# A change to a kernel

A Trainium2 kernel in Tile. Each change is traced through the code before it is run; then its result is given, and at the end why.

## The inputs

From the reference program:

~~~python
D_MODEL = 1024
BATCH = 1
SEQ = 512
DEPTH = 2
N_ATTN_HEADS = 8
HEAD_DIM = D_MODEL // 16
ATTN_DIM = N_ATTN_HEADS * HEAD_DIM
Q_BLOCK = 128
FORGET_BIAS_MEAN = 3.0
POOL_WINDOWS = (2, 4, 8, 16)
N_POOL_GROUPS = len(POOL_WINDOWS)
POOL_GROUP_DIM = D_MODEL // 8
POOL_DIM = N_POOL_GROUPS * POOL_GROUP_DIM
EVEN_IN_DIM = 3 * ATTN_DIM + N_ATTN_HEADS + POOL_DIM
EVEN_MIX_DIM = ATTN_DIM + POOL_DIM
CONV_DIM = D_MODEL
CONV_WIDTH = 31
D_FF = 2816
FFN_CONV_WIDTH = 3
EPS = 1e-6
N_EVEN = (DEPTH + 1) // 2
N_ODD = DEPTH // 2
kernel_name = "fox_pool_conformer_convffn_hybrid"
_drawn_inputs = setup_inputs
def setup_inputs(seed: int = 0) -> dict:
    key = jax.random.key(seed)
    ks = jax.random.split(key, 24)
    nrm = lambda k, shape, s: jax.random.normal(k, shape, jnp.float32) * s
    d = D_MODEL
    return {
        "x": nrm(ks[0], (BATCH, SEQ, d), 1.0),
        "even_norm_g": 1.0 + nrm(ks[1], (N_EVEN, d), 0.05),
        "even_w_in": nrm(ks[2], (N_EVEN, d, EVEN_IN_DIM), d ** -0.5),
        "even_b_f": FORGET_BIAS_MEAN + nrm(ks[3], (N_EVEN, N_ATTN_HEADS), 0.5),
        "even_q_norm_g": 1.0 + nrm(ks[4], (N_EVEN, HEAD_DIM), 0.05),
        "even_k_norm_g": 1.0 + nrm(ks[5], (N_EVEN, HEAD_DIM), 0.05),
        "even_w_pool": nrm(ks[6], (N_EVEN, N_POOL_GROUPS, POOL_GROUP_DIM, POOL_GROUP_DIM), POOL_GROUP_DIM ** -0.5),
        "even_pool_scale": 1.0 + nrm(ks[7], (N_EVEN, POOL_DIM), 0.1),
        "even_w_out": nrm(ks[8], (N_EVEN, EVEN_MIX_DIM, d), EVEN_MIX_DIM ** -0.5),
        "odd_norm_g": 1.0 + nrm(ks[9], (N_ODD, d), 0.05),
        "odd_w_pw1": nrm(ks[10], (N_ODD, d, 2 * CONV_DIM), d ** -0.5),
        "odd_dw_w": nrm(ks[11], (N_ODD, CONV_WIDTH, CONV_DIM), CONV_WIDTH ** -0.5),
        "odd_dw_b": nrm(ks[12], (N_ODD, CONV_DIM), 0.02),
        "odd_ln_g": 1.0 + nrm(ks[13], (N_ODD, CONV_DIM), 0.05),
        "odd_ln_b": nrm(ks[14], (N_ODD, CONV_DIM), 0.02),
        "odd_w_pw2": nrm(ks[15], (N_ODD, CONV_DIM, d), CONV_DIM ** -0.5),
        "ffn_norm_g": 1.0 + nrm(ks[16], (DEPTH, d), 0.05),
        "ffn_w_up": nrm(ks[17], (DEPTH, d, 2 * D_FF), d ** -0.5),
        "ffn_conv_w": nrm(ks[18], (DEPTH, FFN_CONV_WIDTH, 2 * D_FF), FFN_CONV_WIDTH ** -0.5),
        "ffn_conv_b": nrm(ks[19], (DEPTH, 2 * D_FF), 0.02),
        "ffn_w_down": nrm(ks[20], (DEPTH, D_FF, d), D_FF ** -0.5),
    }
def setup_inputs(seed=0):
    import zlib
    import numpy as np
    out = dict(_drawn_inputs(seed))
    spreads = {}
    factors = {'even_q_norm_g': 6.48,
     'even_k_norm_g': 5.615,
     'odd_dw_b': 3.219,
     'odd_ln_b': 6.405,
     'ffn_conv_b': 3.261}
    for name, (base, spread) in spreads.items():
        noise = np.random.default_rng([zlib.crc32(name.encode()), seed]).standard_normal(out[name].shape)
        drawn = base * np.exp(spread * noise) if base else spread * noise
        out[name] = __import__('jax').numpy.asarray(drawn.astype(out[name].dtype))
    for name, factor in factors.items():
        out[name] = (out[name] * factor).astype(out[name].dtype)
    return out
~~~

## The kernel

This version passes the check below.

~~~python
import itertools
import math
from contextlib import ExitStack
import concourse.bass as bass
import concourse.tile as tile
from concourse import mybir
from concourse._compat import with_exitstack
from concourse.masks import make_identity
F32 = mybir.dt.float32
F32R = mybir.dt.float32r
AF = mybir.ActivationFunctionType
ALU = mybir.AluOpType
AX = mybir.AxisListType
P = 128
T = 512
D = 1024
KT = D // P
H = 8
HD = 64
TC = T // 32
NPAIR = H // 2
QB = T // P
DFF = 2816
FT = DFF // P
CW = 31
ENGINES = {"pe": mybir.EngineType.PE, "v": mybir.EngineType.DVE, "s": mybir.EngineType.Activation,
           "g": mybir.EngineType.Pool, "sp": mybir.EngineType.SP}
WINDOWS = (2, 4, 8, 16)
PAD = 16
EPS = 1e-6
MASKED = -1e30
_COLS = (
    ("even_g", KT), ("q_g", 1), ("k_g", 1), ("b_f", 1), ("head", H), ("rows", 6),
    ("inv_pos", PAD), ("pool_scale", 4), ("odd_g", KT), ("ffn_g", 2 * KT), ("dw_b", KT), ("ln_g", KT), ("ln_b", KT), ("dw_w", KT * CW),
    ("cv_w", 2 * 2 * FT * 3), ("cv_b", 2 * 2 * FT),
)
COL, _n = {}, 0
for _name, _w in _COLS:
    COL[_name] = _n
    _n += _w
NCOL = _n
FIRST = COL["odd_g"]
class Plan:
    def __init__(self, free, slots):
        self.free, self.tasks = dict(free), []
        self.slots = {k: [min(free.values())] * n for k, n in slots.items()}
    def add(self, engine, cost, key, fn, *after, lag=0.0, take=(), give=()):
        self.tasks.append((engine, cost, key, fn, after, lag, take, give))
        return len(self.tasks) - 1
    def issue(self):
        n = len(self.tasks)
        into, left, then = [min(self.free.values())] * n, [0] * n, [[] for _ in range(n)]
        for t, task in enumerate(self.tasks):
            for d in task[4]:
                left[t] += 1
                then[d].append(t)
        ready = [t for t in range(n) if left[t] == 0]
        while ready:
            can = []
            for t in ready:
                engine, _, key, _, _, _, take, _ = self.tasks[t]
                if all(self.slots[k] for k in take):
                    at = [into[t]] + [min(self.slots[k]) for k in take]
                    can.append((key, max(at + [self.free.get(engine, at[0])]), t))
            first = min(at for _, at, _ in can)
            _, at, t = min(c for c in can if c[1] <= first + 0.15)
            engine, cost, _, fn, _, lag, take, give = self.tasks[t]
            for k in take:
                self.slots[k].remove(min(self.slots[k]))
            for k in give:
                self.slots[k].append(at + cost)
            self.free[engine] = at + cost
            ready.remove(t)
            for d in then[t]:
                left[d] -= 1
                into[d] = max(into[d], at + cost + lag)
                if left[d] == 0:
                    ready.append(d)
            if fn is not None:
                fn()
@with_exitstack
def hybrid_trunk(ctx: ExitStack, tc: tile.TileContext, x, prm, w_qk, w_v, w_f, w_u, w_pool,
                 w_out, w_pw1, w_dw, w_pw2, w_up, w_down, out):
    nc = tc.nc
    V, S, G, PE = nc.vector, nc.scalar, nc.gpsimd, nc.tensor
    cst = ctx.enter_context(tc.tile_pool(name="cst", bufs=1))
    per = ctx.enter_context(tc.tile_pool(name="per", bufs=1))
    wp = ctx.enter_context(tc.tile_pool(name="wp", bufs=3))
    ps = ctx.enter_context(tc.tile_pool(name="ps", bufs=1, space=bass.MemoryType.PSUM))
    BANKS = {"ps": 3, "s": 4, "o": 1}
    def bank(tag="ps"):
        return ps.tile([P, T], F32, tag=tag, name="bank", bufs=BANKS[tag])
    turn = itertools.cycle(["ps", "s", "ps", "s", "ps", "s", "s", "o"])
    pt = cst.tile([P, NCOL], F32, name="pt")
    res = {"x": per.tile([P, KT, T], F32, tag="x", name="xr")}
    def col(name, i=0, n=1):
        c = COL[name] + i
        return pt[:, c:c + n]
    ones_m = cst.tile([P, P], F32, name="ones_m")
    V.memset(ones_m, 1.0 / D)
    eps = cst.tile([P, 1], F32, name="eps")
    V.memset(eps, EPS)
    warm = cst.tile([P, 1], F32, name="warm")
    S.activation(out=warm, in_=eps, func=AF.Copy)
    ident = cst.tile([P, P], F32, name="ident")
    make_identity(nc, ident)
    def load_raw(src, shape):
        raw = wp.tile([P, *shape], F32, tag="wr", name="raw", bufs=3)
        nc.sync.dma_start(out=raw, in_=src)
        return raw
    def w_high(raw, shape):
        wh = wp.tile([P, *shape], F32R, tag="wh", name="wh", bufs=3)
        S.activation(out=wh, in_=raw, func=AF.Copy)
        return wh
    def w_low(raw, wh, shape, on=V):
        wl = wp.tile([P, *shape], F32R, tag="wl", name="wl", bufs=3)
        on.tensor_tensor(out=wl, in0=raw, in1=wh.bitcast(F32), op=ALU.subtract)
        return wl
    def load_parts(raw, shape, on=V):
        wh = w_high(raw, shape)
        return wh, w_low(raw, wh, shape, on)
    def load(src, shape, on=V):
        return load_parts(load_raw(src, shape), shape, on)
    def products(acc, terms, first=True, last=True):
        n = len(terms)
        for i, (ah, al, bh, bl) in enumerate(terms):
            PE.matmul(acc, lhsT=ah, rhs=bh, start=(first and i == 0), stop=False)
            PE.matmul(acc, lhsT=ah, rhs=bl, start=False, stop=False)
            PE.matmul(acc, lhsT=al, rhs=bh, start=False, stop=(last and i == n - 1))
    def split(src, h, l, g=None):
        if g is None:
            S.activation(out=h, in_=src, func=AF.Copy)
            V.tensor_tensor(out=l, in0=src, in1=h.bitcast(F32), op=ALU.subtract)
        else:
            S.activation(out=h, in_=src, func=AF.Identity, scale=g)
            V.scalar_tensor_tensor(out=l, in0=src, scalar=g, in1=h.bitcast(F32),
                                   op0=ALU.mult, op1=ALU.subtract)
    def fold(src, pool):
        t = pool.tile([P, TC, 32], F32, tag="tt", name="fold")
        V.transpose(out=t.rearrange("p a b -> p (a b)"), in_=src)
        return t[:, :, 0:1]
    def unfold(dst, src):
        V.transpose(out=dst.rearrange("p (a b) -> p a b", b=32), in_=src.to_broadcast([P, TC, 32]))
    def inv_sqrt(src, pool, n=TC):
        r = pool.tile([P, 2 * TC, 1], F32, tag="r16", name="r16", bufs=2)[:, 0:n]
        S.activation(out=r, in_=src, func=AF.Sqrt, bias=eps)
        V.reciprocal(out=r, in_=r)
        return r
    class Normed:
        def __init__(self, gname, goff, tmp):
            self.g, self.goff, self.tmp = gname, goff, tmp
            self.h = per.tile([P, KT, T], F32R, tag="xh", name="xh")
            self.l = per.tile([P, KT, T], F32R, tag="xl", name="xl")
            self.s = per.tile([P, T], F32, tag="ssum", name="ssum")
            self.r = per.tile([P, T], F32, tag="rstd", name="rstd")
        def add(self, k):
            split(res["x"][:, k], self.h[:, k], self.l[:, k], col(self.g, self.goff + k))
            if k == 0:
                S.activation(out=self.s, in_=res["x"][:, k], func=AF.Square)
            else:
                sq = self.tmp.tile([P, T], F32, tag="tt", name="sq")
                S.activation(out=sq, in_=res["x"][:, k], func=AF.Square)
                V.tensor_tensor(out=self.s, in0=self.s, in1=sq, op=ALU.add)
        def finish(self):
            ms = bank("o")
            PE.matmul(ms, lhsT=ones_m, rhs=self.s, start=True, stop=True)
            m16 = fold(ms, self.tmp)
            r16 = inv_sqrt(m16, self.tmp)
            unfold(self.r, r16)
            return m16, r16
    def residual(acc, n, nxt):
        xn = res["x"][:, n]
        V.tensor_tensor(out=xn, in0=acc, in1=xn, op=ALU.add)
        if nxt is None:
            nc.sync.dma_start(out=out[:, n], in_=xn)
        else:
            nxt.add(n)
    own = [slice(0, HD), slice(HD, P)]
    def even_layer(next_norm):
        with tc.tile_pool(name="att", bufs=1) as at, tc.tile_pool(name="att2", bufs=2) as a2, \
                tc.tile_pool(name="att4", bufs=4) as a4:
            idle = bank("o")
            for _ in range(11):
                PE.matmul(idle[:, 0:P], lhsT=ones_m, rhs=ones_m, start=True, stop=True)
            nc.sync.dma_start(out=pt[:, :FIRST], in_=prm[:, :FIRST])
            first_w = (w_f, w_qk[4], w_qk[0])
            raws = [wp.tile([P, KT, P], F32, tag="wr", name="raw", bufs=3) for _ in first_w]
            parts = [(wp.tile([P, KT, P], F32R, tag="wh", name="wh", bufs=3),
                      wp.tile([P, KT, P], F32R, tag="wl", name="wl", bufs=3)) for _ in first_w]
            K2 = KT // 2
            nrm = Normed("even_g", 0, a4)
            accs0 = [bank() for _ in first_w]
            nc.sync.dma_start(out=res["x"][:, 0], in_=x[:, 0])
            for k0 in (0, K2):
                half = slice(k0, k0 + K2)
                for raw, w in zip(raws, first_w):
                    nc.sync.dma_start(out=raw[:, half], in_=w[:, half])
                for k in range(k0 + 1, min(k0 + K2 + 1, KT)):
                    nc.sync.dma_start(out=res["x"][:, k], in_=x[:, k])
            nc.sync.dma_start(out=pt[:, FIRST:], in_=prm[:, FIRST:])
            for k in range(KT):
                nrm.add(k)
                if k % K2 == 0:
                    half = slice(k, k + K2)
                    for raw, (wh, wl) in zip(raws, parts):
                        S.activation(out=wh[:, half], in_=raw[:, half], func=AF.Copy)
                        V.tensor_tensor(out=wl[:, half], in0=raw[:, half],
                                        in1=wh[:, half].bitcast(F32), op=ALU.subtract)
                for acc, (wh, wl) in zip(accs0, parts):
                    products(acc, [(wh[:, k], wl[:, k], nrm.h[:, k], nrm.l[:, k])],
                             first=(k == 0), last=(k == KT - 1))
            def steps(acc, wh, wl):
                for k in range(KT):
                    products(acc, [(wh[:, k], wl[:, k], nrm.h[:, k], nrm.l[:, k])],
                             first=(k == 0), last=(k == KT - 1))
                    yield
            def project(wh, wl):
                acc = bank()
                for _ in steps(acc, wh, wl):
                    pass
                return acc
            m16, r16 = nrm.finish()
            eps_x = at.tile([P, TC, 1], F32, name="eps_x")
            V.tensor_scalar(out=eps_x, in0=m16, scalar1=EPS, scalar2=EPS * EPS - EPS,
                            op0=ALU.mult, op1=ALU.add)
            rtok = at.tile([P, QB, 1], F32, name="rtok")
            for i in range(4):
                rows = slice(32 * i, 32 * i + 32)
                V.tensor_copy(out=rtok[rows], in_=r16[rows].rearrange(
                    "p (t i) o -> p t i o", i=4)[:, :, i])
            at.tile([P, 40], F32, name="gap0")
            ones_h = at.tile([P, P], F32, name="ones_h")
            V.memset(ones_h, 0.0)
            V.memset(ones_h[0:HD, 0:HD], 1.0 / HD)
            V.memset(ones_h[HD:P, HD:P], 1.0 / HD)
            qg8 = at.tile([P, 1], F32, name="qg8")
            V.tensor_scalar(out=qg8, in0=col("q_g"), scalar1=1.0 / math.sqrt(HD), scalar2=None,
                            op0=ALU.mult)
            at.tile([P, 56], F32, name="gap1")
            ident_r = at.tile([P, P], F32R, name="ident_r")
            V.tensor_copy(out=ident_r, in_=ident)
            msk = at.tile([P, P], F32, name="msk")
            G.memset(msk, 0.0)
            G.affine_select(out=msk, in_=msk, compare_op=ALU.is_ge, fill=MASKED, base=0,
                            pattern=[[-1, P]], channel_multiplier=1)
            msk_r = at.tile([P, P], F32R, name="msk_r")
            V.tensor_copy(out=msk_r, in_=msk)
            oth = [own[1], own[0]]
            qB = [at.tile([P, 2, T], F32R, name=f"qB{i}") for i in range(2)]
            f = at.tile([P, T], F32, tag="k0", name="f")
            V.tensor_tensor(out=f, in0=accs0[0], in1=nrm.r, op=ALU.mult)
            e = at.tile([P, T + 64], F32, tag="u", name="e")[:, 0:T]
            S.activation(out=e, in_=f, func=AF.Abs, bias=col("b_f"))
            S.activation(out=e, in_=e, func=AF.Exp, scale=-1.0)
            S.activation(out=e, in_=e, func=AF.Ln, bias=1.0)
            V.tensor_scalar(out=f, in0=f, scalar1=col("b_f"), scalar2=0.0, op0=ALU.add,
                            op1=ALU.min)
            V.tensor_tensor(out=f, in0=f, in1=e, op=ALU.subtract)
            c = at.tile([P, T], F32, tag="mx", name="c")
            V.memset(e, 1.0)
            V.tensor_tensor_scan(out=c, data0=e, data1=f, initial=0.0, op0=ALU.mult, op1=ALU.add)
            ch = at.tile([P, T], F32R, tag="mxh", name="ch")
            cl = at.tile([P, T], F32R, tag="mxl", name="cl")
            split(c, ch, cl)
            ch, cl = ch.bitcast(F32), cl.bitcast(F32)
            def rows_of(out, i):
                t = a4.tile([P, T], F32, tag="tt", name="rows")
                V.tensor_scalar(out=t, in0=ch, scalar1=col("rows", 3 * i),
                                scalar2=col("rows", 3 * i + 2), op0=ALU.mult, op1=ALU.add)
                V.scalar_tensor_tensor(out=out, in0=cl, scalar=col("rows", 3 * i + 1), in1=t,
                                       op0=ALU.mult, op1=ALU.add)
            rows_q = a4.tile([P, T], F32, tag="tt", name="rows_q")
            rows_of(rows_q, 0)
            for i in range(2):
                for b in range(2):
                    V.tensor_copy(out=qB[i][oth[b], b], in_=rows_q[oth[b]])
            rows_k = at.tile([P, T], F32, tag="k0", name="rows_k")
            rows_of(rows_k, 1)
            vhl = per.tile([P, KT, T], F32R, tag="x", name="vhl")
            vh, vl = vhl[:, 0:QB], vhl[:, QB:]
            def values():
                accs = [bank(t) for t in ("s",) * 4]
                for j in range(KT // 2):
                    wh, wl = load(w_v[:, 2 * j:2 * j + 2], [2, T])
                    for t in range(QB):
                        tk = slice(t * P, (t + 1) * P)
                        products(accs[t], [(nrm.h[:, k, tk], nrm.l[:, k, tk], wh[:, k - 2 * j],
                                            wl[:, k - 2 * j]) for k in (2 * j, 2 * j + 1)],
                                 first=(j == 0), last=(j == KT // 2 - 1))
                for t in range(QB):
                    split(accs[t], vh[:, t], vl[:, t], rtok[:, t])
            mh = at.tile([P, KT, T], F32R, name="mh")
            ml = at.tile([P, KT, T], F32R, name="ml")
            def square(acc):
                sq = a4.tile([P, T], F32, tag="tt", name="sq")
                S.activation(out=sq, in_=acc, func=AF.Square)
                return sq
            def mean_square(sq):
                ms = bank("o")
                PE.matmul(ms, lhsT=ones_h, rhs=sq, start=True, stop=True)
                return fold(ms, a4)
            def qk_finish(pr, acc_k, acc_q, m_k, m_q):
                m = at.tile([P, 4, TC, 1], F32, tag="m", name="m")[:, 0:2]
                V.tensor_tensor(out=m[:, 0], in0=m_k, in1=eps_x, op=ALU.add)
                V.tensor_tensor(out=m[:, 1], in0=m_q, in1=eps_x, op=ALU.add)
                r = inv_sqrt(m.rearrange("p a b o -> p (a b) o"), a4, 2 * TC)
                nrmd = []
                for i, (acc, g) in enumerate(((acc_k, col("k_g")), (acc_q, qg8))):
                    t = a4.tile([P, T], F32, tag="tt", name="fac")
                    unfold(t, r[:, i * TC:(i + 1) * TC])
                    V.scalar_tensor_tensor(out=t, in0=acc, scalar=g, in1=t, op0=ALU.mult,
                                           op1=ALU.mult)
                    nrmd.append(t)
                    yield
                kn, qn = nrmd
                kA = a2.tile([P, 2, T], F32R, tag="kA", name="kA")
                kB = a2.tile([P, 2, T], F32R, tag="kB", name="kB")
                qA = a2.tile([P, 2, T], F32R, tag="qA", name="qA")
                for b in range(2):
                    o, p = own[b], oth[b]
                    S.activation(out=kA[o, b], in_=kn[o], func=AF.Copy)
                    S.activation(out=qA[o, b], in_=qn[o], func=AF.Copy)
                    S.activation(out=qA[p, b], in_=qn[o], func=AF.Copy)
                    V.tensor_tensor(out=kA[p, b], in0=kn[o], in1=kA[o, b].bitcast(F32),
                                    op=ALU.subtract)
                    V.tensor_tensor(out=qB[pr % 2][o, b], in0=qn[o], in1=qA[o, b].bitcast(F32),
                                    op=ALU.subtract)
                    yield
                    G.tensor_copy(out=kB[o, b], in_=kA[o, b].bitcast(F32))
                    V.tensor_scalar(out=kB[p, b], in0=rows_k[p],
                                    scalar1=col("head", 2 * pr + b)[p], scalar2=None,
                                    op0=ALU.mult)
                    yield
                ready[pr] = kA, kB, qA, qB[pr % 2]
            def pool_mix(g, acc):
                w = WINDOWS[g]
                u = at.tile([P, T + 64], F32, tag="u", name="u")[:, 0:PAD + T]
                G.memset(u[:, 0:PAD], 0.0)
                V.tensor_tensor(out=u[:, PAD:], in0=acc, in1=nrm.r, op=ALU.mult)
                yield
                cur, sh = u, 1
                while sh < w:
                    nx = a2.tile([P, PAD + T], F32, tag="us", name="us")
                    if 2 * sh < w:
                        G.memset(nx[:, 0:PAD], 0.0)
                    G.tensor_tensor(out=nx[:, PAD:], in0=cur[:, PAD:],
                                    in1=cur[:, PAD - sh:PAD + T - sh], op=ALU.add)
                    cur, sh = nx, 2 * sh
                    yield
                mx = at.tile([P, T], F32, tag="mx", name="mx")
                V.scalar_tensor_tensor(out=mx, in0=cur[:, PAD:], scalar=1.0 / w, in1=u[:, PAD:],
                                       op0=ALU.mult, op1=ALU.subtract)
                V.tensor_tensor(out=mx[:, 0:w - 1], in0=cur[:, PAD:PAD + w - 1],
                                in1=col("inv_pos", 0, w - 1), op=ALU.mult)
                V.tensor_tensor(out=mx[:, 0:w - 1], in0=mx[:, 0:w - 1],
                                in1=u[:, PAD:PAD + w - 1], op=ALU.subtract)
                yield
                xh = at.tile([P, T], F32R, tag="mxh", name="mxh")
                xl = at.tile([P, T], F32R, tag="mxl", name="mxl")
                split(mx, xh, xl)
                wh, wl = load(w_pool[:, g], [P])
                for _ in range(4):
                    yield
                acc = bank()
                products(acc, [(wh, wl, xh, xl)])
                split(acc, mh[:, NPAIR + g], ml[:, NPAIR + g], col("pool_scale", g))
            def out_step(job, k, first, last):
                acc, wh, wl = job
                products(acc, [(wh[:, k], wl[:, k], mh[:, k], ml[:, k])], first, last)
            ready, started, did = {}, [], []
            EARLY = [(n, k) for k in (4, 5, 0, 1, 6, 2) for n in range(2)]
            EARLY += [(2, k) for k in (4, 5, 6, 0, 1, 2, 7)]
            jobs = [("k", 2), ("q", 2), ("u", 0), ("k", 3), ("q", 3), ("u", 1), ("u", 2),
                    ("u", 3)]
            source = {"k": lambda i: w_qk[4 + i], "q": lambda i: w_qk[i], "u": lambda i: w_u[i]}
            def fill():
                def fetch(n):
                    return load(source[jobs[n][0]](jobs[n][1]), [KT, P], G)
                later = [(1, finish1)]
                acc, sq, ms = {}, {}, {}
                w = fetch(0)
                for n, (kind, i) in enumerate(jobs):
                    nxt_w = fetch(n + 1) if n + 1 < len(jobs) else None
                    acc[kind] = bank()
                    for _ in steps(acc[kind], *w):
                        yield
                        later = [(t - 1, f) for t, f in later
                                 if t > 1 or next(f, later) is not later]
                    w = nxt_w
                    if kind == "u":
                        later.append((1, pool_mix(i, acc["u"])))
                        continue
                    sq[kind] = square(acc[kind])
                    def stats(kind=kind, i=i, got=dict(acc), sq=sq[kind]):
                        ms[kind] = mean_square(sq)
                        yield
                        if kind == "q":
                            yield from qk_finish(i, got["k"], got["q"], ms["k"], ms["q"])
                    later.append((3, stats()))
                for n, k in EARLY:
                    if n == 2 and later:
                        for _, f in later:
                            for _ in f:
                                yield
                        later = []
                    if n == len(started):
                        started.append((bank(), *load(w_out[n], [KT, P], G)))
                        did.append([])
                    out_step(started[n], k, not did[n], False)
                    did[n].append(k)
                    yield
                    later = [(t - 1, f) for t, f in later
                             if t > 1 or next(f, later) is not later]
                for _, f in later:
                    for _ in f:
                        yield
            m_k, m_q = mean_square(square(accs0[1])), mean_square(square(accs0[2]))
            for _ in qk_finish(0, accs0[1], accs0[2], m_k, m_q):
                pass
            values()
            accs1 = [project(*load(source[t](1), [KT, P])) for t in "kq"]
            m_k, m_q = mean_square(square(accs1[0])), mean_square(square(accs1[1]))
            finish1 = qk_finish(1, accs1[0], accs1[1], m_k, m_q)
            def logits(pr, b, qb):
                kA, kB, qA, qb_ = ready[pr]
                n = (qb + 1) * P
                tk = slice(qb * P, n)
                s = bank("s")
                sn = s[:, 0:n]
                PE.matmul(sn, lhsT=qA[:, b, tk], rhs=kA[:, b, 0:n], start=True, stop=False)
                PE.matmul(sn, lhsT=qb_[:, b, tk], rhs=kB[:, b, 0:n], start=False, stop=False)
                PE.matmul(s[:, tk], lhsT=ident_r, rhs=msk_r, start=False, stop=True)
                nm = a4.tile([P, 1], F32, tag="nm", name="nm")
                V.tensor_reduce(out=nm, in_=sn, axis=AX.X, op=ALU.max, negate=True)
                p = a4.tile([P, T], F32, tag="p", name="p", bufs=3)
                z = a4.tile([P, 1], F32, tag="z", name="z")
                S.activation(out=p[:, 0:n], in_=sn, func=AF.Exp, bias=nm, accum_out=z)
                V.reciprocal(out=z, in_=z)
                V.tensor_scalar(out=p[:, 0:n], in0=p[:, 0:n], scalar1=z, scalar2=None,
                                op0=ALU.mult)
                return p
            def turned(p, qb, ph, pl):
                pT = bank("s")
                for j in range(qb + 1):
                    PE.transpose(pT[:, j * P:(j + 1) * P], p[:, j * P:(j + 1) * P], ident)
                at_ = slice(qb, 4 * qb + 1, 3)
                with tc.high_priority():
                    split(pT[:, 0:(qb + 1) * P].rearrange("p (j q) -> p j q", q=P), ph[:, at_],
                          pl[:, at_])
            def weighted(pr, b, ph, pl):
                acc = bank("o")
                vc = slice(pr * P, (pr + 1) * P)
                for j in range(QB):
                    blk = slice(4 * j, 3 * j + QB)
                    products(acc[:, j * P:T], [(vh[:, j, vc], vl[:, j, vc], ph[:, blk], pl[:, blk])],
                             first=(j == 0), last=(j == QB - 1))
                split(acc[own[b]], mh[own[b], pr], ml[own[b], pr])
            PACE = 2.3
            items = [(pr, b, qb) for pr in range(NPAIR) for b in range(2)
                     for qb in reversed(range(QB))]
            fl, done = fill(), 0
            with tc.manual_schedule(engines={mybir.EngineType.PE}):
                pend = [logits(*items[0]), logits(*items[1])]
                after = None
                for i, (pr, b, qb) in enumerate(items):
                    if qb == QB - 1:
                        ph = at.tile([P, 13, P], F32R, tag="ph", name="ph")
                        pl = at.tile([P, 13, P], F32R, tag="pl", name="pl")
                    ahead = items[min(i + 2, len(items) - 1)]
                    while done < PACE * (i + 1) or ahead[0] not in ready:
                        done += 1
                        if next(fl, 0) == 0:
                            break
                    if i + 2 < len(items):
                        pend.append(logits(*ahead))
                    if after is not None:
                        weighted(*after)
                        after = None
                    turned(pend.pop(0), qb, ph, pl)
                    if qb == 0:
                        after = pr, b, ph, pl
                weighted(*after)
                for _ in fl:
                    pass
            res["x"] = per.tile([P, KT, T], F32, tag="x", name="xr")
            for k in range(KT):
                nc.sync.dma_start(out=res["x"][:, k], in_=x[:, k])
            nxt = next_norm()
            for n in range(KT):
                job = started[n] if n < len(started) else (bank(next(turn)),
                                                    *load(w_out[n], [KT, P]))
                done_k = did[n] if n < len(did) else []
                order = [k for k in (4, 5, 6, 0, 1, 2, 7, 3) if k not in done_k]
                for k in order:
                    out_step(job, k, not done_k and k == order[0], k == order[-1])
                residual(job[0], n, nxt)
            nxt.finish()
            return nxt
    FOURS = (0, 2, 1, 5, 3, 4, 5, 5)
    ON_G = (14, 11, 10, 9, 8, 5, 3, 2)
    APART = (0, 1, 2, 4, 5, 6, 7)
    def odd_layer(nrm, next_norm):
        with tc.tile_pool(name="cnv", bufs=1) as cv, tc.tile_pool(name="cnv2", bufs=2) as c2, \
                tc.tile_pool(name="cnv4", bufs=4) as c4, \
                tc.tile_pool(name="cnv6", bufs=6) as c6, \
                tc.tile_pool(name="cnvd", bufs=2, space=bass.MemoryType.DRAM) as dr:
            v = cv.tile([P, KT, T], F32, name="v")
            ones_t = cv.tile([P, P], F32R, name="ones_t")
            w4 = cv.tile([P, KT * 32], F32, name="w4")
            nc.sync.dma_start(out=w4, in_=w_dw)
            eye = cv.tile([P, 2, 32], F32, name="eye")[:, 0:1]
            fourth = [slice(32 * q, 32 * q + 32) for q in range(4)]
            for q in fourth:
                V.tensor_copy(out=eye[q, 0], in_=ident[q, q])
            stack = [cv.tile([P, 4, CW + T], F32, name=f"stack{i}") for i in range(2)]
            for st in stack:
                G.memset(st[:, :, 0:CW], 0.0)
            sv = cv.tile([P, T], F32, name="sv")
            sq = cv.tile([P, T], F32, name="sqs")
            mus = cv.tile([P, T], F32, name="mus")
            rs = cv.tile([P, T], F32, name="rs")
            zh = cv.tile([P, KT, T], F32R, name="zh")
            dg = cv.tile([P, sum(FOURS), 4, 32], F32, tag="zl", name="dg")
            for i in range(KT):
                m0, m1 = sum(FOURS[:i]), sum(FOURS[:i + 1])
                if m0 < m1:
                    n = 4 * FOURS[i]
                    wi = w4[:, 32 * i:32 * i + n].rearrange("p (m o) -> p m o", o=1)
                    G.tensor_tensor(out=dg[:, m0:m1].rearrange("p m g c -> p (m g) c"),
                                    in0=eye.to_broadcast([P, n, 32]),
                                    in1=wi.to_broadcast([P, n, 32]), op=ALU.mult)
            V.memset(rs[:, 0:P], -1.0 / P)
            V.tensor_copy(out=ones_t, in_=rs[:, 0:P])
            v0, v0h, v0l = mus, zh[:, KT - 2], zh[:, KT - 1]
            plan = Plan({"pe": 0.0, "v": -4.0, "s": -4.0, "g": -4.0, "sp": -12.0},
                        {"raw": 3, "wh": 3, "wl": 3, "ps": 3, "s": 4, "o": 1, "a": 2, "tt": 2,
                         "u": 4, "d": 2, "stack0": 1, "stack1": 1, "y2": 2, "tap": 6})
            add = plan.add
            r_known = add(None, 0.0, 0.0, None, lag=5.0)
            squares = {}
            def conv(i, pivot, sums):
                mine = {}
                s0, s1 = 4 * FOURS[i], 4 * FOURS[i] + ON_G[i]
                y = v[:, i]
                def wcol(s):
                    return col("dw_w", i * CW + CW - 1 - s)
                def shifted(s):
                    return mine["u"][:, CW - s:CW - s + T]
                def gemm(j):
                    tag = ("ps", "ps", "ps", "o")[(2 * i + j) % 4]
                    def raw():
                        mine["raw", j] = load_raw(w_pw1[2 * i + j], [KT, P])
                    def high():
                        mine["wh", j] = w_high(mine["raw", j], [KT, P])
                    def low():
                        mine["wl", j] = w_low(mine["raw", j], mine["wh", j], [KT, P])
                    def mm():
                        mine["acc", j] = bank(tag)
                        wh, wl = mine["wh", j], mine["wl", j]
                        products(mine["acc", j], [(wh[:, k], wl[:, k], nrm.h[:, k], nrm.l[:, k])
                                                  for k in range(KT)])
                    key = i + 0.4 * j
                    t = add("sp", 1.4, key - 9.0, raw, lag=2.2, take=["raw"])
                    t = add("s", 0.95, key - 9.0, high, t, take=["wh"])
                    t = add("v", 1.14, key - 9.0, low, t, take=["wl"], give=["raw"])
                    return add("pe", 5.2, key - 6.2, mm, t, take=[tag], give=["wh", "wl"]), tag
                def times_r(j):
                    mine["g", j] = c2.tile([P, T], F32, tag=("a", "tt")[j], name="ab")
                    V.tensor_tensor(out=mine["g", j], in0=mine["acc", j], in1=nrm.r, op=ALU.mult)
                def sigmoid():
                    S.activation(out=mine["g", 1], in_=mine["g", 1], func=AF.Sigmoid)
                def zeros():
                    mine["u"] = c4.tile([P, CW + T], F32, tag="u", name="u")
                    G.memset(mine["u"][:, 0:CW], 0.0)
                def gated():
                    V.tensor_tensor(out=mine["u"][:, CW:], in0=mine["g", 0], in1=mine["g", 1],
                                    op=ALU.mult)
                (t0, tag0), (t1, tag1) = gemm(0), gemm(1)
                key = i - 2.8
                z = add("g", 0.06, key, zeros, take=["u"])
                t0 = add("v", 0.6, key, lambda: times_r(0), t0, r_known, take=["a"], give=[tag0])
                t1 = add("v", 0.6, key, lambda: times_r(1), t1, r_known, take=["tt"], give=[tag1])
                t1 = add("s", 0.55, key, sigmoid, t1)
                u = add("v", 0.6, key, gated, t0, t1, z, give=["a", "tt"])
                def spill():
                    mine["d"] = dr.tile([P, 3 + T], F32, tag="d", name="d")
                    nc.sync.dma_start(out=mine["d"], in_=mine["u"][:, CW - 3:])
                def fetch(n):
                    nc.sync.dma_start(out=stack[i % 2][fourth[n], :, CW:],
                                      in_=mine["d"][:, 3 - n:3 - n + T].rearrange(
                                          "(g c) t -> c g t", c=32))
                def mean(n):
                    if n == 0:
                        mine["c"] = bank("s")
                    PE.matmul(mine["c"], lhsT=ones_t, rhs=(v0h, v0l)[n], start=(n == 0), stop=False)
                def four(m):
                    for g in range(4):
                        PE.matmul(mine["c"][fourth[g]], lhsT=dg[:, sum(FOURS[:i]) + m, g],
                                  rhs=stack[i % 2][:, g, CW - 4 * m:CW - 4 * m + T],
                                  start=False, stop=(m == FOURS[i] - 1))
                used, parts = [], []
                if i > 0:
                    st = f"stack{i % 2}"
                    t = add("sp", 0.8, -9.0, spill, u, lag=2.2, take=["d"])
                    t = add(None, 0.0, 0.0, None, t, take=[st])
                    used = [add("sp", 0.4, -9.0, lambda n=n: fetch(n), t, lag=2.6)
                            for n in range(4)]
                    add(None, 0.0, 0.0, None, *used, give=["d"])
                    t = add("pe", 0.22, i - 2.0, lambda: mean(0), pivot[0], take=["s"])
                    t = add("pe", 0.22, i - 2.0, lambda: mean(1), pivot[1], t)
                    for m in range(FOURS[i]):
                        t = add("pe", 0.94, i - 2.0, lambda m=m: four(m), t, *used,
                                give=[st] * (m == FOURS[i] - 1))
                    parts.append(t)
                def begin_g():
                    mine["y2"] = c2.tile([P, T], F32, tag="y2", name="y2")
                    S.activation(out=mine["y2"], in_=shifted(s0), func=AF.Identity,
                                 scale=wcol(s0), bias=col("dw_b", i))
                def tap_s(s):
                    mine[s] = c6.tile([P, T], F32, tag="tap", name="tap")
                    S.activation(out=mine[s], in_=shifted(s), func=AF.Identity, scale=wcol(s))
                def tap_g(s):
                    G.tensor_tensor(out=mine["y2"], in0=mine["y2"], in1=mine[s], op=ALU.add)
                g = b = add("s", 0.6, i + 2.8, begin_g, u, take=["y2"])
                for s in range(s0 + 1, s1):
                    t = add("s", 0.61, i + 2.8, lambda s=s: tap_s(s), b, take=["tap"])
                    g = add("g", 1.23, i + 2.8, lambda s=s: tap_g(s), g, t, lag=0.1, give=["tap"])
                used.append(g)
                def begin_v(s):
                    mine["e"] = bank("s")
                    V.tensor_scalar(out=mine["e"], in0=shifted(s), scalar1=wcol(s), scalar2=None,
                                    op0=ALU.mult)
                def tap_v(s):
                    acc = mine["e" if i in APART else "c"]
                    V.scalar_tensor_tensor(out=acc, in0=shifted(s), scalar=wcol(s), in1=acc,
                                           op0=ALU.mult, op1=ALU.add)
                for s in range(s1, CW):
                    key = i + 1.3 + (2 * s >= s1 + CW)
                    if s == s1 and i in APART:
                        t = add("v", 0.67, key, lambda s=s: begin_v(s), u, lag=0.13, take=["s"])
                    else:
                        t = add("v", 0.67, key, lambda s=s: tap_v(s), u,
                                parts[0] if s == s1 else t, lag=0.13)
                used.append(t)
                add(None, 0.0, 0.0, None, *used, give=["u"])
                def total(out, acc, y2):
                    V.tensor_tensor(out=out, in0=mine[acc], in1=y2, op=ALU.add)
                def square():
                    squares[i] = c2.tile([P, T], F32, tag="a", name="sq")
                    S.activation(out=squares[i], in_=y, func=AF.Square)
                if i > 0:
                    key = i + 2.4
                    if i in APART:
                        g = add("v", 0.6, key, lambda: total(mine["y2"], "e", mine["y2"]), g, t,
                                give=["s"])
                        parts.append(g)
                    else:
                        parts += [g, t]
                    t = add("v", 0.6, key, lambda: total(y, "c", mine["y2"]), *parts,
                            give=["s", "y2"])
                    q = add("s", 0.55, key, square, t, take=["a"])
                    if i < KT - 1:
                        sums[0] = add("g", 1.23, i + 8.5, lambda: G.tensor_tensor(
                            out=sv, in0=sv, in1=y, op=ALU.add), t, sums[0])
                        sums[1] = add("g", 1.23, i + 8.5, lambda: G.tensor_tensor(
                            out=sq, in0=sq, in1=squares[i], op=ALU.add), q, sums[1], give=["a"])
                    return pivot, sums
                def high():
                    S.activation(out=v0h, in_=v0, func=AF.Copy)
                def low():
                    V.tensor_tensor(out=v0l, in0=v0, in1=v0h.bitcast(F32), op=ALU.subtract)
                def first_mean():
                    mine["c"] = bank("s")
                    PE.matmul(mine["c"], lhsT=ones_t, rhs=v0h, start=True, stop=False)
                    PE.matmul(mine["c"], lhsT=ones_t, rhs=v0l, start=False, stop=True)
                t = add("v", 0.6, -9.0, lambda: total(v0, "e", mine["y2"]), g, t,
                        give=["s", "y2"])
                h = add("s", 0.55, -9.0, high, t)
                l = add("v", 0.6, -9.0, low, h)
                t = add("pe", 0.43, -9.0, first_mean, l, take=["s"])
                t = add("v", 0.6, -9.0, lambda: total(y, "c", v0), t, give=["s"])
                return (h, l), [
                    add("g", 1.83, 5.0, lambda: G.tensor_copy(out=sv, in_=y), t),
                    add("s", 0.55, 1.0, lambda: S.activation(out=sq, in_=y, func=AF.Square), t)]
            pivot, sums = None, None
            for i in range(KT):
                pivot, sums = conv(i, pivot, sums)
            with tc.manual_schedule(engines=set(ENGINES.values())):
                plan.issue()
            S.activation(out=warm, in_=eps, func=AF.Sqrt)
            mu = bank("s")
            PE.matmul(mu, lhsT=ones_m, rhs=sv, start=True, stop=False)
            m2 = bank("o")
            PE.matmul(m2, lhsT=ones_m, rhs=sq, start=True, stop=False)
            PE.matmul(mu, lhsT=ones_m, rhs=v[:, KT - 1], start=False, stop=True)
            PE.matmul(m2, lhsT=ones_m, rhs=squares[KT - 1], start=False, stop=True)
            zl = cv.tile([P, KT, T], F32R, tag="zl", name="zl")
            def less_mean(k):
                V.tensor_tensor(out=v[:, k], in0=v[:, k], in1=mus, op=ALU.subtract)
            def parts_of(k):
                y, g, b = v[:, k], col("ln_g", k), col("ln_b", k)
                V.tensor_tensor(out=y, in0=y, in1=rs, op=ALU.mult)
                S.activation(out=zh[:, k], in_=y, func=AF.Silu, scale=g, bias=b)
                S.activation(out=y, in_=y, func=AF.Silu, scale=g, bias=b)
            def low_part(k):
                V.tensor_tensor(out=zl[:, k], in0=v[:, k], in1=zh[:, k].bitcast(F32),
                                op=ALU.subtract)
            with tc.manual_schedule(engines={ENGINES["v"]}):
                mu16 = fold(mu, c2)
                var = cv.tile([P, TC, 1], F32, name="var")
                V.tensor_tensor(out=var, in0=mu16, in1=mu16, op=ALU.mult)
                unfold(mus, mu16)
                m216 = fold(m2, c2)
                V.tensor_tensor(out=var, in0=m216, in1=var, op=ALU.subtract)
                V.tensor_scalar(out=var, in0=var, scalar1=0.0, scalar2=None, op0=ALU.max)
                less_mean(0)
                r16 = inv_sqrt(var, c2)
                unfold(rs, r16)
                parts_of(0)
                for k in range(1, KT):
                    less_mean(k)
                    parts_of(k)
                    if k > 1:
                        low_part(k - 2)
                low_part(KT - 2)
                low_part(KT - 1)
            nxt = next_norm()
            K2 = KT // 2
            def half(n, k0):
                w = load(w_pw2[n:n + 2, :, k0:k0 + K2].rearrange("n p k c -> p n k c"), [2, K2, P])
                return [[(w[0][:, i, k], w[1][:, i, k], zh[:, k0 + k], zl[:, k0 + k])
                         for k in range(K2)] for i in range(2)]
            terms = half(0, 0) + half(2, 0) + half(4, 0)
            accs = [bank(t) for t in ("ps", "ps", "ps", "s", "s", "s")]
            for k in range(K2):
                for n in range(6):
                    ah, al, bh, _ = terms[n][k]
                    PE.matmul(accs[n], lhsT=ah, rhs=bh, start=(k == 0), stop=False)
                    PE.matmul(accs[n], lhsT=al, rhs=bh, start=False, stop=False)
                for n in range(6):
                    ah, _, _, bl = terms[n][k]
                    PE.matmul(accs[n], lhsT=ah, rhs=bl, start=False, stop=False)
            for n in (0, 2, 4):
                terms = half(n, K2)
                for i in range(2):
                    products(accs[n + i], terms[i], first=False)
                    residual(accs[n + i], n + i, nxt)
            for n in (6, 7):
                wh, wl = load(w_pw2[n], [KT, P])
                acc = bank("ps")
                products(acc, [(wh[:, k], wl[:, k], zh[:, k], zl[:, k]) for k in range(KT)])
                residual(acc, n, nxt)
            nxt.finish()
            return nxt
    def ffn(layer, nrm, next_norm):
        with tc.tile_pool(name="ffn", bufs=1) as fp, tc.tile_pool(name="ffn2", bufs=2) as f2:
            ah = fp.tile([P, FT, T], F32R, name="ah")
            al = fp.tile([P, FT, T], F32R, name="al")
            for i in range(FT):
                ys = []
                for j in range(2):
                    wh, wl = load(w_up[layer, 2 * i + j], [KT, P])
                    acc = bank(next(turn))
                    products(acc, [(wh[:, k], wl[:, k], nrm.h[:, k], nrm.l[:, k])
                                   for k in range(KT)])
                    ct = layer * 2 * FT + j * FT + i
                    u = f2.tile([P, T], F32, tag="tt", name="u")
                    V.tensor_tensor(out=u, in0=acc, in1=nrm.r, op=ALU.mult)
                    y = f2.tile([P, T], F32, tag=f"y{j}", name="y")
                    S.activation(out=y, in_=u, func=AF.Identity, scale=col("cv_w", 3 * ct + 2),
                                 bias=col("cv_b", ct))
                    for s in (1, 2):
                        V.scalar_tensor_tensor(out=y[:, s:], in0=u[:, 0:T - s],
                                               scalar=col("cv_w", 3 * ct + 2 - s), in1=y[:, s:],
                                               op0=ALU.mult, op1=ALU.add)
                    ys.append(y)
                S.activation(out=ys[0], in_=ys[0], func=AF.Silu)
                V.tensor_tensor(out=ys[0], in0=ys[0], in1=ys[1], op=ALU.mult)
                split(ys[0], ah[:, i], al[:, i])
            nxt = next_norm(f2)
            for n in range(KT):
                acc = bank(next(turn))
                for k0 in range(0, FT, KT):
                    kk = min(KT, FT - k0)
                    wh, wl = load(w_down[layer, n][:, k0:k0 + kk], [kk, P])
                    products(acc, [(wh[:, k], wl[:, k], ah[:, k0 + k], al[:, k0 + k])
                                   for k in range(kk)], first=(k0 == 0), last=(k0 + kk == FT))
                residual(acc, n, nxt)
            if nxt is not None:
                nxt.finish()
            return nxt
    tmp = ctx.enter_context(tc.tile_pool(name="tmp", bufs=2))
    n1 = even_layer(lambda: Normed("ffn_g", 0, tmp))
    n2 = ffn(0, n1, lambda fp: Normed("odd_g", 0, tmp))
    n3 = odd_layer(n2, lambda: Normed("ffn_g", KT, tmp))
    ffn(1, n3, lambda fp: None)
def _tiles(w, order=None):
    k, n = w.shape
    t = w.reshape(k // P, P, n // P, P).transpose(2, 1, 0, 3)
    return t if order is None else t[order]
def _columns(v):
    return v.reshape(-1, P).T
def kernel(**inputs):
    import numpy as np
    import concourse.bacc as bacc
    from concourse.bass_utils import run_bass_kernel_spmd
    a = {k: np.asarray(v) for k, v in inputs.items()}
    w_in = a["even_w_in"][0]
    A = H * HD
    q, k, v, f, u = np.split(w_in, [A, 2 * A, 3 * A, 3 * A + H], axis=1)
    w_f = np.zeros((D, P), np.float32)
    b_f = np.zeros((P, 1), np.float32)
    head = np.zeros((P, H), np.float32)
    rows = np.zeros((P, 6), np.float32)
    for p in (0, 8, 16, 24, 64, 72, 80, 88):
        w_f[:, p:p + H] = f
        b_f[p:p + H, 0] = a["even_b_f"][0]
        head[p:p + H] = np.eye(H, dtype=np.float32)
        rows[p:p + H] = ((1, 0, 0, 0, 0, 1), (0, 1, 0, 0, 0, 1), (0, 0, 1, -1, 0, 0),
                         (0, 0, 1, 0, -1, 0))[p % 64 // 8]
    prm = {
        "even_g": _columns(a["even_norm_g"]), "odd_g": _columns(a["odd_norm_g"]),
        "ffn_g": _columns(a["ffn_norm_g"]),
        "q_g": np.concatenate([a["even_q_norm_g"][0]] * 2)[:, None],
        "k_g": np.concatenate([a["even_k_norm_g"][0]] * 2)[:, None],
        "b_f": b_f, "pool_scale": _columns(a["even_pool_scale"]),
        "dw_b": _columns(a["odd_dw_b"]), "ln_g": _columns(a["odd_ln_g"]),
        "ln_b": _columns(a["odd_ln_b"]),
        "dw_w": a["odd_dw_w"][0].reshape(CW, KT, P).transpose(2, 1, 0).reshape(P, -1),
        "cv_w": a["ffn_conv_w"].reshape(2, 3, 2 * FT, P).transpose(3, 0, 2, 1).reshape(P, -1),
        "cv_b": _columns(a["ffn_conv_b"]), "head": head, "rows": rows,
        "inv_pos": np.broadcast_to((1.0 / np.arange(1, PAD + 1)).astype(np.float32), (P, PAD)),
    }
    prm = np.concatenate([prm[n] for n, _ in _COLS], axis=1)
    w_dw = np.zeros((D, 32), np.float32)
    w_dw[:, :CW] = a["odd_dw_w"][0][::-1].T
    w_dw = w_dw.reshape(KT, 4, 32, 8, 4).transpose(4, 2, 0, 3, 1).reshape(P, -1)
    pairs = np.arange(2 * KT).reshape(2, KT).T.reshape(-1)
    fpairs = np.arange(2 * FT).reshape(2, FT).T.reshape(-1)
    arrays = {
        "x": a["x"][0].T.reshape(KT, P, T).transpose(1, 0, 2),
        "prm": prm,
        "w_qk": np.concatenate([_tiles(q), _tiles(k)]),
        "w_v": v.reshape(KT, P, A).transpose(1, 0, 2),
        "w_f": _tiles(w_f)[0],
        "w_u": _tiles(u),
        "w_pool": a["even_w_pool"][0].transpose(1, 0, 2),
        "w_out": _tiles(a["even_w_out"][0]),
        "w_pw1": _tiles(a["odd_w_pw1"][0], pairs),
        "w_dw": w_dw,
        "w_pw2": _tiles(a["odd_w_pw2"][0]),
        "w_up": np.stack([_tiles(w, fpairs) for w in a["ffn_w_up"]]),
        "w_down": np.stack([_tiles(w) for w in a["ffn_w_down"]]),
    }
    nc = bacc.Bacc("TRN2", target_bir_lowering=False, num_devices=1)
    given, args = {}, []
    for name, arr in arrays.items():
        arr = np.ascontiguousarray(arr)
        given[f"in_{name}"] = arr
        args.append(nc.dram_tensor(f"in_{name}", arr.shape, mybir.dt.from_np(arr.dtype),
                                   kind="ExternalInput").ap())
    args.append(nc.dram_tensor("out_0", (P, KT, T), F32, kind="ExternalOutput").ap())
    with tile.TileContext(nc) as tc:
        hybrid_trunk(tc, *args)
    r = run_bass_kernel_spmd(nc, [given], core_ids=[0])
    o = r.results[0]["out_0"]
    return np.ascontiguousarray(o.transpose(1, 0, 2).reshape(D, T).T)[None]
~~~

## The check

Each version is built for the chip and then run in the instruction-level simulator with its race detector on. The run must end, and the outputs must be finite and agree with the reference within bounds. A version can fail by a data race, a semaphore race, a deadlock, NaN or inf, wrong values, a read of memory that it has not written, or a refusal by the build. The simulator fills memory that was never written with NaN and refuses most reads of bytes that still belong to an earlier tile. Tile gives a tile its slot at its first write; tiles of one tag take their slots in the order in which the code first writes them, while other ready work may be reordered; a deadlock over slots is found when the kernel is built.

## Change 1, to the kernel above

~~~diff
--- before.py
+++ after.py
@@ -375,7 +375,7 @@
             source = {"k": lambda i: w_qk[4 + i], "q": lambda i: w_qk[i], "u": lambda i: w_u[i]}
             def fill():
                 def fetch(n):
-                    return load(source[jobs[n][0]](jobs[n][1]), [KT, P], G)
+                    return load(source[jobs[n][0]](jobs[n][1]), [KT, P])
                 later = [(1, finish1)]
                 acc, sq, ms = {}, {}, {}
                 w = fetch(0)
@@ -397,6 +397,7 @@
                         if kind == "q":
                             yield from qk_finish(i, got["k"], got["q"], ms["k"], ms["q"])
                     later.append((3, stats()))
+                w = load(w_out[0], [KT, P])
                 for n, k in EARLY:
                     if n == 2 and later:
                         for _, f in later:
@@ -404,8 +405,9 @@
                                 yield
                         later = []
                     if n == len(started):
-                        started.append((bank(), *load(w_out[n], [KT, P], G)))
+                        started.append((bank(), *w))
                         did.append([])
+                        w = load(w_out[n + 1], [KT, P]) if n < 2 else None
                     out_step(started[n], k, not did[n], False)
                     did[n].append(k)
                     yield
@@ -436,8 +438,7 @@
                 z = a4.tile([P, 1], F32, tag="z", name="z")
                 S.activation(out=p[:, 0:n], in_=sn, func=AF.Exp, bias=nm, accum_out=z)
                 V.reciprocal(out=z, in_=z)
-                V.tensor_scalar(out=p[:, 0:n], in0=p[:, 0:n], scalar1=z, scalar2=None,
-                                op0=ALU.mult)
+                S.activation(out=p[:, 0:n], in_=p[:, 0:n], func=AF.Copy, scale=z)
                 return p
             def turned(p, qb, ph, pl):
                 pT = bank("s")
@@ -482,13 +483,18 @@
                 weighted(*after)
                 for _ in fl:
                     pass
+            raws = [load_raw(w_out[3], [KT, P])]
             res["x"] = per.tile([P, KT, T], F32, tag="x", name="xr")
             for k in range(KT):
                 nc.sync.dma_start(out=res["x"][:, k], in_=x[:, k])
+                if k in (1, 3):
+                    raws.append(load_raw(w_out[len(raws) + 3], [KT, P]))
             nxt = next_norm()
             for n in range(KT):
-                job = started[n] if n < len(started) else (bank(next(turn)),
-                                                    *load(w_out[n], [KT, P]))
+                if n >= len(started):
+                    raw = raws.pop(0) if raws else load_raw(w_out[n], [KT, P])
+                    started.append((bank(next(turn)), *load_parts(raw, [KT, P])))
+                job = started[n]
                 done_k = did[n] if n < len(did) else []
                 order = [k for k in (4, 5, 6, 0, 1, 2, 7, 3) if k not in done_k]
                 for k in order:
~~~

### Trace

1. The diff, in order.
 - `fetch` drops `G`, so the low parts (tag "wl") are subtracted on VectorE.
 - `w = load(w_out[0], [KT, P])` is added before the `EARLY` loop: tags "wr", "wh", "wl".
 - `started.append((bank(), *w))` takes the preloaded pair, and `w = load(w_out[n + 1], [KT, P]) if n < 2 else None` loads the next pair at once. Same tags, and a "ps" bank.
 - In `logits`, the scaling of `p` moves from VectorE to ScalarE, reading `z` as `scale`.
 - After attention, raw loads of w_out[3], [4] and [5] are issued among the x loads (tag "wr"), and the last loop appends to `started`.

2. `fetch` on VectorE. `w_low(raw, wh, shape, on=V)` subtracts `wh.bitcast(F32)` from `raw`, all in SBUF, exactly as `values()` does through `load`. Values and slot order are untouched, so this hunk leaves correctness alone.

3. Which slots do the weight loads share? `w_high` writes a tile with `tag="wh", ... bufs=3`, and `w_low` one with `tag="wl", ... bufs=3`. `pool_mix` contains `wh, wl = load(w_pool[:, g], [P])`, so a pool weight takes a slot from the same three of each tag as w_out does. A slot is freed only once its tile's last reader is done.

4. Last readers of w_out[0] and w_out[1]. `EARLY` gives n = 0 and 1 the k values 4, 5, 0, 1, 6, 2, which is 12 entries. The remaining k are 7 and 3, run in the last loop by `order = [k for k in (4, 5, 6, 0, 1, 2, 7, 3) if k not in done_k]`. Both tiles therefore keep a "wh" and a "wl" slot until after all the attention. For n = 2, `EARLY` gives 4, 5, 6, 0, 1, 2, 7 and leaves 3, so w_out[2] also lives into the last loop.

5. Question: are all pool weights taken before those three tiles fill the tag? The nexts of `pool_mix` must be counted.
 - Each pass of the `later` list calls `next` once on an entry whose count is 1 or less.
 - pool_mix(2), w = 8: next 1 writes `u`; nexts 2 to 4 run sh = 1, 2, 4; next 5 writes `mx`; next 6 splits and loads w_pool; nexts 7 to 9 are idle; next 10 multiplies.
 - pool_mix(3), w = 16: next 1 is `u`; nexts 2 to 5 run sh = 1, 2, 4, 8; next 6 is `mx`; next 7 loads; next 11 multiplies.

6. Placing them in time.
 - jobs[6] is ("u", 2), and its generator is appended as `(1, pool_mix(...))` after its own eight steps.
 - jobs[7] is ("u", 3), with eight steps and one pass after each, so pool_mix(2) receives nexts 1 to 8. Its load falls on step 6, ahead of everything new.
 - pool_mix(3) is appended after step 8 and has had no next when `w = load(w_out[0], [KT, P])` is written.

7. The `EARLY` trips by hand in the new code.
 - Trip 1, (0, 4): `len(started)` is 0, so started[0] is the preloaded w_out[0], and w_out[1] is loaded. The pass gives pool_mix(2) its next 9 and pool_mix(3) its next 1.
 - Trip 2, (1, 4): started[1] is w_out[1]. The expression `if n < 2` is true for n = 1, so w_out[2] is loaded here. The pass gives pool_mix(2) next 10, its multiply, and pool_mix(3) next 2.
 - Trip 7, (0, 1): the pass gives pool_mix(3) next 7, which writes `load(w_pool[:, 3], [P])`.
 - Trip 13, (2, 4): the `if n == 2 and later` block drains what is left. In the old code w_out[2] was loaded only after that drain, on this trip; now it was loaded eleven trips earlier.

8. "wh" order from job 7 on: job 7's weight, w_pool[2], w_out[0], w_out[1], w_out[2], w_pool[3]. Job 7's weight ends with that job's matmuls, and w_pool[2] with next 10 in trip 2, so w_out[0], [1] and [2] all obtain slots. w_pool[3] is then the fourth live tile over three slots. First writes within one tag follow code order, so w_pool[3] cannot move ahead of w_out[2].

9. Can any of the three slots come free before w_pool[3] is written?
 - w_out[0] needs its k = 7 product, `out_step` reading `mh[:, 7]`. That column is written by `split(acc, mh[:, NPAIR + g], ...)` with g = 3, inside pool_mix(3), after `products(acc, [(wh, wl, xh, xl)])` on w_pool[3].
 - w_out[1] has the same dependency. w_out[2] reads k = 7 in `EARLY` itself, and k = 3 later.
 - TensorE is under `tc.manual_schedule(engines={mybir.EngineType.PE})`, so its order is code order. The pool_mix(3) products are traced in the `EARLY` part and stand before every last-loop `out_step`.
 So w_pool[3]'s high part waits for a w_out tile to be released, and each such release waits for a product that needs w_pool[3]. That is a closed cycle, independent of timing. The "wl" tag closes it a second time.

10. Could PACE change the interleaving? `PACE` and `ready` only decide when `next(fl, 0)` is called. The sequence inside `fill()` is fixed, so the count in steps 5 to 8 stands.

11. The remaining hunks. `S.activation(..., func=AF.Copy, scale=z)` reads `z` after `V.reciprocal`; the Trainium skill's ScalarE page says scale may be a per-partition pointer operand, and `p` is in place elementwise. In the tail, raws w_out[3], [4] and [5] fill three "wr" slots, which earlier raw tiles have left. They are popped in order for n = 3, 4 and 5, then n = 6 and 7 load directly. `started` grows in step with n, while `did` keeps length 3, so `done_k` is empty for n >= 3. No other fault shows there.

12. Forecast: the early load of w_out[2] occupies the third "wh"/"wl" slot that w_pool[3] needs, and w_out[0] to [2] cannot finish without pool group 3. The cycle is certain on every schedule and should be met while the kernel is built, before any value is computed.

Verdict before the run: it deadlocks (chance of passing: 3 in 100).

### Result

The version deadlocked.

~~~text
DeadlockException: Deadlock detected!
Tile raw_1800 (needed by I-1801, InstDMACopy from kernel.py::109) is waiting for a slot of tag 'wr' of pool 'wp' (bufs=3); all of that tag's slots are held by raw_1717, raw_1791, raw_1796.
Tile wh_1719 (needed by I-1720, InstActivation from kernel.py::113) is waiting for a slot of tag 'wh' (without tag= or offset=, a tile's tag is its name) of pool 'wp' (bufs=3); all of that tag's slots are held by wh_1583, wh_1590, wh_1620.
If the tiles on a line above must be live at the same time, raise bufs= for their tag or give some of them another tag.
  line 869, in kernel: with tile.TileContext(nc) as tc:
~~~

## Trying a fix

Steps 7 to 9 found it: wh_1719, likely w_pool[3], waits behind wh_1583, wh_1590 and wh_1620, likely w_out[0] to [2]; raw_1800 waits as a consequence. The w_out[2] preload must follow w_pool[3]'s load; trip 12 keeps it ahead of use.

~~~diff
--- before.py
+++ after.py
@@ -408,5 +408,6 @@
                         started.append((bank(), *w))
                         did.append([])
-                        w = load(w_out[n + 1], [KT, P]) if n < 2 else None
+                    if (n, k) in ((0, 4), (1, 2)):
+                        w = load(w_out[n + 1], [KT, P])
                     out_step(started[n], k, not did[n], False)
                     did[n].append(k)
~~~

At trip 12 pool_mix(3) has already had next 7, its load, and next 11, its multiply. So w_pool[3] takes the third "wh" and "wl" slots and releases them to w_out[2] without needing any w_out product. Trip 13 still takes the third "ps" bank after the drain. The tail raws wait only for earlier work. The remaining risk is a hidden fault in the ScalarE scaling or the tail, neither of which has run yet. Chance of passing: 90 in 100.

The patched version passed the check.

The run confirms that the patched version builds and passes the check; it was not run on a chip. The patch cures the fault: the `w_out[2]` load moves behind the `w_pool[3]` load. It gives up part of the preload, since the raw copy and both parts of `w_out[2]` now start on trip 12, one trip ahead of use. The tile names behind the message's numbers were guesses, marked "likely"; the patch moves only the `w_out[2]` load and the deadlock is gone, which bears them out. The words "without needing any w_out product" hold for the data alone: in TensorE's code order the `w_pool[3]` products stand behind the `w_out` products of trips 1 to 11, but those read only `w_out[0]` and `w_out[1]`, and none needs `w_out[2]`.

## Why change 1 failed

The deciding rule comes from the check's slot order and the message: tiles of one tag take slots in code order, and a slot returns only after its tile's last reader. A tile that other holders' last readers depend on must therefore be written before those holders fill the tag.

The first kernel was protected by loading `w_out[2]` on trip 13, after `pool_mix(3)` had loaded on trip 7 and multiplied on trip 11.

On a chip. The build stops while the instructions are being ordered, so no program exists and nothing reaches a chip.

The trace in hindsight. The trace's forecast was right, and steps 8 and 9 decided it. Step 7 says the `n == 2` block "drains what is left"; nothing is left, since `pool_mix(3)` ends with next 11 on trip 11, so `later` is empty on trip 13. Step 8's order "job 7's weight, w_pool[2]" omits `w_pool[1]`, loaded between them on pass 5 of job 6; it is multiplied at pass 1 of job 7, so the result stands. Step 11 says the tail raws fill slots "which earlier raw tiles have left"; in the failing version one slot was still held and a later raw waited, a consequence of the same cycle. The patched version keeps that tail. Step 9 carries TensorE's code order on to the last loop, which stands outside the `tc.manual_schedule` block; the cycle needs no such order, since the k = 7 product of each of the three tiles reads `mh[:, 7]`.

To carry over. When a weight load is moved earlier in a shared tag, count the tiles live at each later first write in code order, and where they fill the tag, check that at least one holder can be released without the tile that is waiting.
